# Two-layer transformer trunk with hybrid mixer, dense and mixture-of-experts feed-forward

A Trainium2 kernel in raw Bass, and a series of changes to it. Each change is traced through the code, then its result is given.

The kernel runs two transformer layers on 256 tokens: each layer has a mixer, then a feed-forward part, which is a dense SwiGLU in the first layer and eight experts with top-two routing in the second. SP streams weights through a ring of 7 slots, Pool makes constants and rotary embeddings, PE does the matmuls and transposes into the eight banks of `ps`, and ACT and DVE evacuate and combine them. In the expert loop DVE builds the selection matrices `gsel` and `gwsel`, PE gathers the tokens into banks 0 to 3, runs the expert and scatters its result into the same banks, and DVE adds these to `yacc`, which lies in `prob`. The engines are ordered by counting semaphores such as `sel_ready`, `gather_filled`, `scatter_filled` and `y_added`, whose waits in the loop are computed from the trip index `e`. After the loop `add_norm(3, parts)` reads `yacc`, normalises into `x`, and SP stores the output.

## The inputs

The reference program's inputs, by name, type and shape:

~~~text
x: float32 [1, 256, 1024]
c: float32 [1, 1024]
positions: int32 [1, 256]
w_mod: float32 [1024, 12288]
b_mod: float32 [12288]
w_in: float32 [2, 1024, 3576]
dsa_w_uk: float32 [2, 4, 64, 128]
dsa_w_uv: float32 [2, 4, 128, 64]
dsa_kv_norm: float32 [2, 128]
mlstm_conv_w: float32 [2, 4, 1024]
mlstm_conv_b: float32 [2, 1024]
mlstm_gate_b: float32 [2, 2, 4]
nsa_cmp_pos: float32 [2, 2, 32, 64]
nsa_cmp_w1: float32 [2, 2, 2048, 128]
nsa_cmp_w2: float32 [2, 2, 128, 64]
grp_norm: float32 [2, 1024]
w_out: float32 [2, 1024, 1024]
ln_g: float32 [2, 2, 1024]
ln_b: float32 [2, 2, 1024]
ffn_w_gate: float32 [1, 1024, 2816]
ffn_w_up: float32 [1, 1024, 2816]
ffn_w_down: float32 [1, 2816, 1024]
moe_router: float32 [1, 1024, 8]
moe_w_gate: float32 [1, 8, 1024, 3584]
moe_w_up: float32 [1, 8, 1024, 3584]
moe_w_down: float32 [1, 8, 3584, 1024]
~~~

## The kernel

This version passes the check below. Parts that the changes do not touch are left out, as marked.

~~~python
from contextlib import ExitStack
import numpy as np
import concourse.bass as bass
from concourse import mybir
F32 = mybir.dt.float32
I32 = mybir.dt.int32
U32 = mybir.dt.uint32
ALU = mybir.AluOpType
ACT = mybir.ActivationFunctionType
X = mybir.AxisListType.X
P = 128
D = 1024
T = 256
TILES = T // P
DEPTH = 2
KD = D // P
HEADS = 4
DH_V = 64
D_C = 128
DH_R = 32
DH_B = 128
DH_C = 64
K_SEL = T // 4
N_CMP = (T - 32) // 16 + 1
F_DENSE = 2816
F_EXP = 3584
EXPERTS = 8
ALPHA = (2 * DEPTH) ** 0.25
SCALE_A = (64 + DH_R) ** -0.5
SCALE_B = DH_B ** -0.5
SCALE_C = DH_C ** -0.5
NEG = -1e30
TAKEN = -3e38
TWO_PI = 2.0 * np.pi
RING = 7
SLOT = 3072
MODW = SLOT // KD
FC = 256
C_DENSE = F_DENSE // FC
C_EXP = F_EXP // FC
MOD_SLOTS = 3 * D // MODW
PROJ = [312, 384, 320, 384, 384, 384, 384, 384, 384, 256]
OFF = dict(qn=0, qr=256, ckv=384, kr=512, iq=544, ik=800, iw=864, mq=868, mk=1380, mv=1892, mi=2404,
           mf=2408, mo=2412, nq=2924, nkc=3180, nvc=3244, nks=3308, nvs=3372, nkw=3436, nvw=3500, ng=3564)
PICK = [("qr", 0, 128), ("kr", 0, 32), ("ckv", 0, 128), ("iw", 0, 4), ("mi", 0, 4), ("mf", 0, 4), ("ng", 0, 12),
# ... lines 46 to 49 left out
UNITS = [("A", 0), ("A", 1), ("S", 0), ("S", 1), ("W", 0), ("W", 1)]
FILL = [[(8 + 2 * n, 9 + 2 * n) for n in range(6)] + [(20, 21, 22, 23)],
# ... lines 52 to 99 left out
JOBS = plan_jobs()
SLOTS = plan_ring()
MOE0 = len(SLOTS)
assert MOE0 % RING == 0 and (2 * C_EXP) % RING == 0
def build_trunk(nc, dram, out):
# ... lines 105 to 108 left out
    with ExitStack() as ctx:
        def sb(name, shape, dt=F32):
            return ctx.enter_context(nc.sbuf_tensor(name, shape, dt))
        sems = {}
        def S(name):
            if name not in sems:
                sems[name] = ctx.enter_context(nc.semaphore(name))
            return sems[name]
# ... lines 117 to 147 left out
        ropeT = sb("ropeT", [P, 3, T])
        ones, before = ropeT[:, 0, 0:P], ropeT[:, 1, 0:P]
        ckvn = sb("ckvn", [P, TILES, D_C])
        ckvT = sb("ckvT", [P, T])
# ... lines 152 to 165 left out
        prob = sb("prob", [P, 2, HEADS, T])
        yacc = prob[:, :, :, :].rearrange("p a h t -> p a (h t)")
        r2 = sb("r2", [P, 3072])
        PTs = r2[:, 0:1024].rearrange("p (k n) -> p k n", k=2)
# ... lines 170 to 206 left out
        eps6 = sb("eps6", [P, 1])
        router = sb("router", [P, KD, EXPERTS])
        lg = sb("lg", [P, TILES, EXPERTS])
        top8 = sb("top8", [P, TILES, EXPERTS])
        idx8 = sb("idx8", [P, TILES, EXPERTS], U32)
        idxf = sb("idxf", [P, TILES, EXPERTS])
        w12 = sb("w12", [P, TILES, 2])
        oh = sb("oh", [P, 2, TILES, EXPERTS])
        routed = sb("routed", [P, TILES, EXPERTS])
        table = sb("table", [P, 2 * TILES, EXPERTS])
        now = sb("now", [P, 2 * TILES])
        flag = sb("flag", [1, EXPERTS], I32)
        modrow = nc.dram_tensor("modrow", (2 * DEPTH, 3 * D), F32)
        ps = ctx.enter_context(nc.psum_tensor("ps", [P, 8, 512], F32))
        GU, TB, XB, ACC = 0, 2, 3, 4
        def bank(*job):
            return ps[:, place[job][0], :]
        def full(eng, *job):
            b, use = place[job]
            eng.wait_ge(S(f"bank_full{b}"), use + 1)
        def emptied(*job):
            return S(f"bank_free{place[job][0]}")
        def copied(eng, *job):
            b, use = place[job]
            eng.wait_ge(S(f"bank_free{b}"), use + 1)
        def slot_full(eng, n, more=0):
            eng.wait_ge(S(f"slot_full{n % RING}"), 16 * (n // RING + 1) + more)
        def chain(eng, name):
            count = [0]
            def link(ins):
                count[0] += 1
                ins.then_inc(S(name), 1)
                eng.wait_ge(S(name), count[0])
            return link
        for b in range(8):
            S(f"bank_full{b}")
            S(f"bank_free{b}")
        for b in range(RING):
            S(f"slot_full{b}")
        block = ctx.enter_context(nc.Block())
        @block.sync
        def _(sp):
            src = {"mod": dram["mod"], "in": dram["w_in"], "w1": dram["w1"], "out": dram["w_out"], "ffn": dram["ffn"]}
            sp.dma_start(ccol[:, :], dram["c"]).then_inc(S("c_in"), 16)
            def load(n):
                if n >= RING:
                    last = SLOTS[n - RING][4]
                    if isinstance(last, int):
                        sp.wait_ge(S("down_done"), last + 1)
                    else:
                        full(sp, *last)
                if n < MOE0:
                    arr, l, col, w, _ = SLOTS[n]
                    a = src[arr]
                    if arr in ("mod", "ffn"):
                        s = a[col // SLOT]
                    elif arr == "in":
                        s = a[l, col * P:(col + w) * P].rearrange("(p n) -> p n", p=P)
                    else:
                        s = a[l, :, col:col + w]
                    sp.dma_start(ring[:, n % RING, 0:w], s).then_inc(S(f"slot_full{n % RING}"), 16)
                else:
                    sp.dma_start(ring[:, n % RING, :], dram["moe"][n - MOE0]).then_inc(S(f"slot_full{n % RING}"), 16)
            for n in range(MOE0 + RING):
                load(n)
                if n == 1:
                    sp.dma_start(x[:, :, :], dram["x"].rearrange("(t p) n -> p t n", p=P)).then_inc(S("x_in"), 16)
            def load_expert(e, q):
                sp.wait_ge(S("down_done"), (q - RING) // 2 + 1 + C_DENSE + C_EXP * e)
                sp.dma_start(ring[:, q % RING, :],
                             dram["moe"][bass.ds(e * (2 * C_EXP) + q, 1)].rearrange("a p n -> p (a n)")
                             ).then_inc(S(f"slot_full{q % RING}"), 16)
            with sp.Fori(0, EXPERTS - 1) as e:
                for q in range(RING, 2 * C_EXP + RING):
                    load_expert(e, q)
            for q in range(RING, 2 * C_EXP):
                load_expert(EXPERTS - 1, q)
            sp.wait_ge(S("x_done"), 2 * DEPTH)
            sp.dma_start(out.rearrange("(t p) n -> p t n", p=P), x[:, :, :]).then_inc(S("stored"), 16)
            sp.wait_ge(S("stored"), 16)
        @block.gpsimd
        def _(pool):
            link = chain(pool, "pool_order")
            g = nc.gpsimd
            g.memset(ident[:, :], 0.0)
            g.memset(cm[:, :], 0.0)
            g.memset(cmT[:, :], 0.0)
            g.memset(cmpa[:, :, :], 0.0)
            g.memset(cmpm[:, :, :], 1.0)
            g.memset(vbd[:, :, :], 0.0)
            g.memset(Pc[:, :, :, :], 0.0)
            link(g.memset(mvt[:, :, :, DH_B:DH_B + 1], 1.0))
            g.affine_select(out=ident[:, :], in_=ident[:, :], compare_op=ALU.not_equal, fill=1.0, base=0,
                            pattern=[[-1, P]], channel_multiplier=1)
            g.affine_select(out=cm[:, P:T], in_=cm[:, P:T], compare_op=ALU.is_ge, fill=NEG, base=0,
                            pattern=[[-1, P]], channel_multiplier=1)
            g.affine_select(out=cmT[:, 0:P], in_=cmT[:, 0:P], compare_op=ALU.is_ge, fill=NEG, base=0,
                            pattern=[[1, P]], channel_multiplier=-1)
            for m, fill in ((cmpa, NEG), (cmpm, 0.0)):
                ins = g.affine_select(out=m[:, :, :], in_=m[:, :, :], compare_op=ALU.is_ge, fill=fill, base=-31,
                                pattern=[[P, TILES], [-16, N_CMP]], channel_multiplier=1)
            ins.then_inc(S("consts"), 1)
            g.dma_start(bmod[:, :], dram["b_mod"]).then_inc(S("bmod_in"), 16)
            g.dma_start(pos[:, :], dram["positions"]).then_inc(S("pos_in"), 16)
            g.dma_start(freq[:, :], dram["inv_freq"].partition_broadcast(P)).then_inc(S("pos_in"), 16)
            g.dma_start(router[:, :, :], dram["router"]).then_inc(S("router_in"), 16)
            def load_small(l):
                g.dma_start(lw[:, :], dram["lw"][l]).then_inc(S("small_in"), 16)
                g.dma_start(gn[:, :], dram["grp_norm"][l].partition_broadcast(P)).then_inc(S("small_in"), 16)
                g.dma_start(kvn[:, :], dram["kv_norm"][l].partition_broadcast(P)).then_inc(S("small_in"), 16)
                g.dma_start(gbt[:, :], dram["gate_b"][l]).then_inc(S("small_in"), 16)
            def store_row(i):
                copied(pool, "row", i)
                half, part = divmod(i, 8)
                g.dma_start(modrow[half:half + 1, part * MODW:(part + 1) * MODW],
                            rowst[:, i % 2, :]).then_inc(S(f"row_stored{i % 2}"), 16)
            def load_mod(half):
                for i in range(2):
                    pool.wait_ge(S(f"row_stored{i}"), 64 * (half + 1))
                if half:
                    pool.wait_ge(S("u_done"), half)
                g.dma_start(modss[:, :, :].rearrange("p a n -> p (a n)"),
                            modrow[half, 0:2 * D].partition_broadcast(P)).then_inc(S("modss_in"), 16)
            def load_gate(half):
                if half:
                    pool.wait_ge(S("z_done"), half)
                g.dma_start(modg[:, :], modrow[half, 2 * D:3 * D].partition_broadcast(P)
                            ).then_inc(S("modg_in"), 16)
            def load_ln(half):
                g.dma_start(lnp, dram["ln"][half].partition_broadcast(P)).then_inc(S("ln_in"), 16)
            def rope(l):
                copied(pool, "A1_1", l)
                if l == 0:
                    pool.wait_ge(S("angles"), 1)
                if l > 0:
                    full(pool, "ropeT", l - 1)
                v = A1[:, :, 0:160].rearrange("p t (h r) -> p t h r", h=5)
                c5 = cs[:, :, :].unsqueeze(2).broadcast_to([P, TILES, 5, 16])
                s5 = sn[:, :, :].unsqueeze(2).broadcast_to([P, TILES, 5, 16])
                o1, o2 = rot[:, :, 0:5, 0:16], rot[:, :, 0:5, 16:32]
                g.tensor_tensor(o1, v[:, :, :, 0:16], c5, ALU.mult)
                link(g.tensor_tensor(rtmp[:, :, :, :], v[:, :, :, 16:32], s5, ALU.mult))
                g.tensor_tensor(o1, o1, rtmp[:, :, :, :], ALU.subtract)
                link(g.tensor_tensor(o2, v[:, :, :, 0:16], s5, ALU.mult))
                link(g.tensor_tensor(rtmp[:, :, :, :], v[:, :, :, 16:32], c5, ALU.mult))
                link(g.tensor_tensor(o2, o2, rtmp[:, :, :, :], ALU.add))
                for t in range(TILES):
                    last = g.tensor_copy(rot[:, t, 5:8, :], rot[:, t, 4:5, :].broadcast_to([P, 3, DH_R]))
                last.then_inc(S("rope_done"), 1)
            def gate_scans(l):
                pool.wait_ge(S("lse_done"), l + 1)
                g.memset(scanA[:, 0:P], 0.0)
# ... lines 359 to 370 left out
            for l in range(DEPTH):
# ... lines 372 to 391 left out
                if l + 1 < DEPTH:
                    load_small(l + 1)
            link(g.iota(iotai, pattern=[[1, T]], base=0, channel_multiplier=0))
            link(g.tensor_copy(iota, iotai))
            g.memset(ones, 1.0)
            link(g.memset(before, 1.0))
            g.affine_select(out=before, in_=before, compare_op=ALU.is_gt, fill=0.0, base=0,
                            pattern=[[1, P]], channel_multiplier=-1).then_inc(S("iota_ready"), 1)
        @block.tensor
        def _(pe):
# ... lines 402 to 404 left out
            def begin(*job):
                assert next(order) == job, job
                b, use = place[job]
                if use:
                    pe.wait_ge(S(f"bank_free{b}"), use)
                return ps[:, b, :]
            def end(ins, *job):
                ins.then_inc(S(f"bank_full{place[job][0]}"), 1)
            waited = set()
            def weights(arr, l, i):
                n = slot_of[arr, l][i]
                if n not in waited:
                    slot_full(pe, n)
                    waited.add(n)
                return ring[:, n % RING, :]
            def row(i):
                o = begin("row", i)
                w = weights("mod", 0, i).rearrange("p (k n) -> p k n", k=KD)
                for k in range(KD):
                    mm(o[0:1, 0:MODW], csil[:, k:k + 1], w[:, k, :], start=(k == 0), stop=False)
                end(mm(o[0:1, 0:MODW], ident[0:32, i:i + 1], bmod[:, :], start=False, stop=True), "row", i)
            def transposes(src, name, l, *tag):
                for t in range(TILES):
                    for kk in range(2):
                        o = begin(name, l, *tag, t, kk)
                        for i in range(4):
                            k = 4 * kk + i
                            ins = tr(o[:, i * P:(i + 1) * P], src[:, t, k * P:(k + 1) * P], ident[:, :])
                        end(ins, name, l, *tag, t, kk)
            def proj_rows(o, w, a, b, t):
                for k in range(KD):
                    ins = mm(o, uT[:, k, t * P:(t + 1) * P], w[:, k, a:b], start=(k == 0), stop=(k == KD - 1))
                return ins
            def proj_cols(o, w, a, b):
                for k in range(KD):
                    ins = mm(o, w[:, k, a:b], uT[:, k, :], start=(k == 0), stop=(k == KD - 1))
                return ins
# ... lines 442 to 450 left out
                def win(i):
                    return weights("in", l, i)[:, 0:KD * PROJ[i]].rearrange("p (k n) -> p k n", k=KD)
# ... lines 453 to 489 left out
                def mqk(i):
                    o = begin(f"mqk{i}", l)
                    for j in range(2):
                        b = 2 * i + j + 1
                        ins = proj_cols(o[:, j * T:(j + 1) * T], win(4 + b // 3), (b % 3) * P, (b % 3 + 1) * P)
                    end(ins, f"mqk{i}", l)
# ... lines 496 to 692 left out
                for job in JOBS[:JOBS.index(("uT", l, 1, 1, 1)) + 1]:
                    last_use[place[job][0]] = job
                for job in last_use.values():
                    copied(pe, *job)
            def swiglu(nb, chunks, first, slots):
                n0, more = slots
                for c in range(chunks + 1):
                    if c > 0:
                        pe.wait_ge(S("h_ready"), first + c)
                        for j in range(nb):
                            for b in range(2):
                                ins = tr(ps[:, TB, (2 * j + b) * P:(2 * j + b + 1) * P],
                                         hbuf[:, j, b * P:(b + 1) * P], ident[:, :])
                        ins.then_inc(S("hT_filled"), 1)
                    if c < chunks:
                        for s in range(2):
                            slot_full(pe, n0 + 2 * c + s, more)
                        for j in range(nb):
                            for k in range(KD):
                                w = ring[:, (n0 + 2 * c + k // 4) % RING, (k % 4) * 512:(k % 4 + 1) * 512]
                                ins = mm(ps[:, GU + j, :], uT[:, k, j * P:(j + 1) * P], w,
                                         start=(k == 0), stop=(k == KD - 1))
                        ins.then_inc(S("gu_filled"), 1)
                    if c > 0:
                        pe.wait_ge(S("hT_ready"), first + c)
                        for j in range(nb):
                            for b in range(2):
                                w = ring[:, (n0 + 2 * (c - 1) + b) % RING, 2048:3072]
                                for half in range(2):
                                    ins = mm(ps[:, ACC + 2 * j + half, :], hT[:, j, b, :],
                                             w[:, half * 512:(half + 1) * 512],
                                             start=(c == 1 and b == 0), stop=(c == chunks and b == 1))
                        ins.then_inc(S("down_done"), 1)
            def expert(e, nb):
                pe.wait_ge(S("sel_ready"), e + 1)
                for kp in range(4):
                    for i in range(2):
                        k = 2 * kp + i
                        for t in range(TILES):
                            ins = mm(ps[:, kp, i * T:i * T + nb * P], u[:, t, k * P:(k + 1) * P],
                                     gsel[:, t, 0:nb * P], start=(t == 0), stop=(t == 1))
                    ins.then_inc(S("gather_filled"), 1)
                pe.wait_ge(S("gather_ready"), 4 * e + 4)
                for j in range(nb):
                    for t in range(TILES):
                        ins = tr(ps[:, XB, j * T + t * P:j * T + (t + 1) * P], gwsel[:, t, j * P:(j + 1) * P],
                                 ident[:, :])
                ins.then_inc(S("gwT_filled"), 1)
                swiglu(nb, C_EXP, C_EXP * e + C_DENSE, (MOE0, 16 * (2 * C_EXP // RING) * e))
                pe.wait_ge(S("gwT_ready"), e + 1)
                pe.wait_ge(S("oe_ready"), e + 1)
                for t in range(TILES):
                    for half in range(2):
                        for j in range(nb):
                            ins = mm(ps[:, 2 * t + half, :], gwT[:, j, t * P:(t + 1) * P],
                                     oe[:, j, half * 512:(half + 1) * 512], start=(j == 0), stop=(j == nb - 1))
                        ins.then_inc(S("scatter_filled"), 1)
                pe.wait_ge(S("y_added"), 4 * e + 4)
            mixer(0)
            swiglu(2, C_DENSE, 0, (slot_of["ffn", 0][0], 0))
            mixer(1)
            pe.wait_ge(S("router_in"), 16)
            for t in range(TILES):
                for k in range(KD):
                    ins = mm(ps[:, XB, t * 8:(t + 1) * 8], uT[:, k, t * P:(t + 1) * P], router[:, k, :],
                             start=(k == 0), stop=(k == KD - 1))
            ins.then_inc(S("logits_filled"), 1)
            pe.wait_ge(S("routed_done"), 1)
            mm(ps[:, TB, 0:8], before[:, :], routed[:, 0, :], start=True, stop=True)
            mm(ps[:, TB, 8:16], ones[:, :], routed[:, 0, :], start=True, stop=False)
            mm(ps[:, TB, 8:16], before[:, :], routed[:, 1, :], start=False, stop=True)
            mm(ps[:, TB, 16:24], ones[:, :], routed[:, 0, :], start=True, stop=False)
            mm(ps[:, TB, 16:24], ones[:, :], routed[:, 1, :], start=False, stop=True).then_inc(S("slots_filled"), 1)
            pe.wait_ge(S("flag_ready"), 1)
            with pe.Fori(0, EXPERTS) as e:
                two = pe.value_load(flag[0:1, bass.ds(e, 1)], min_val=0, max_val=1)
                with pe.If(two > 0):
                    expert(e, 2)
                with pe.Else():
                    expert(e, 1)
        @block.scalar
        def _(act):
            link = chain(act, "act_order")
            a_ = nc.scalar.activation
            def copy(o, i):
                return a_(o, i, ACT.Copy)
            def row(i):
                full(act, "row", i)
                if i >= 2:
                    act.wait_ge(S(f"row_stored{i % 2}"), 16 * (i // 2))
                b = bank("row", i)
                copy(rowst[:, i % 2, :], b[0:1, 0:MODW]).then_inc(emptied("row", i), 1)
            def transposed(name, l, *tag):
                for t in range(TILES):
                    for kk in range(2):
                        job = (name, l, *tag, t, kk)
                        full(act, *job)
                        copy(uT[:, 4 * kk:4 * kk + 4, t * P:(t + 1) * P],
                             bank(*job).rearrange("p (k n) -> p k n", k=4)).then_inc(emptied(*job), 1)
            def mixer(l):
                if l == 0:
                    act.wait_ge(S("c_in"), 16)
                    a_(csil[:, :], ccol[:, :], ACT.Silu).then_inc(S("csil_done"), 1)
                    act.wait_ge(S("angle_folded"), 1)
                    a_(sn[:, :, :], ang[:, :, :], ACT.Sin)
                    a_(cs[:, :, :], ang2[:, :, :], ACT.Sin).then_inc(S("angles"), 1)
                    for i in range(8):
                        row(i)
                transposed("uT", l, 0)
                for t in range(2):
                    job = (f"A1_{t}", l)
                    full(act, *job)
                    copy(A1[:, t, :], bank(*job)[:, 0:312]).then_inc(emptied(*job), 1)
                job = ("iq", l)
                full(act, *job)
# ... lines 808 to 833 left out
                def mqk(i):
                    job = (f"mqk{i}", l)
                    full(act, *job)
                    if i == 0:
                        act.wait_ge(S("raw_padded"), l + 1)
                    copy(rawv[:, 2 * i:2 * i + 2, 3:3 + T], bank(*job).rearrange("p (b t) -> p b t", b=2)
                         ).then_inc(emptied(*job), 1)
                def relus(t):
                    for odd, name in enumerate(("lgE", "lgO")):
                        job = (f"{name}{t}", l)
                        full(act, *job)
                        if odd == 0 and t == 1:
                            act.wait_ge(S("rel_used"), 2 * l + 1)
                        n = (t + 1) * P
                        a_(rel[:, odd:odd + 3:2, 0:n], bank(*job).rearrange("p (b t) -> p b t", b=2)[:, :, 0:n],
                           ACT.Relu).then_inc(emptied(*job), 1)
# ... lines 850 to 902 left out
                def exps(n):
                    kind, t = UNITS[n]
                    m = (t + 1) * P
                    sc = SCALE_A if kind == "A" else SCALE_C
                    act.wait_ge(S("prob_ready"), 6 * l + n + 1)
                    for h in range(HEADS):
                        ins = a_(prob[:, n % 2, h, 0:m], prob[:, n % 2, h, 0:m], ACT.Exp, scale=sc,
                                 bias=mx[:, n, h:h + 1], accum_out=rs[:, n, h:h + 1])
                    ins.then_inc(S("exp_done"), 1)
# ... lines 912 to 954 left out
            def ln_root(i):
                act.wait_ge(S("var_ready"), i + 1)
                a_(lsd[:, :], mv2[:, :, 1], ACT.Sqrt, bias=eps5[:, :]).then_inc(S("std_ready"), 1)
            def swiglu(nb, chunks, first):
                for c in range(chunks + 1):
                    if c > 0:
                        act.wait_ge(S("hT_filled"), first + c)
                        copy(hT[:, 0:nb, :, :], ps[:, TB, 0:nb * 256].rearrange("p (j b s) -> p j b s", j=nb, b=2)
                             ).then_inc(S("hT_ready"), 1)
                    if c < chunks:
                        act.wait_ge(S("gu_filled"), first + c + 1)
                        a_(sgb[:, 0:nb, :], ps[:, GU:GU + nb, 0:FC], ACT.Silu).then_inc(S("silu_done"), 1)
            def expert(e, nb):
                for kp in range(4):
                    act.wait_ge(S("gather_filled"), 4 * e + kp + 1)
                    copy(uT[:, 2 * kp:2 * kp + 2, 0:nb * P],
                         ps[:, kp, :].rearrange("p (i s) -> p i s", i=2)[:, :, 0:nb * P]).then_inc(S("gather_ready"), 1)
                act.wait_ge(S("gwT_filled"), e + 1)
                copy(gwT[:, 0:nb, :], ps[:, XB, 0:nb * T].rearrange("p (j t) -> p j t", j=nb)).then_inc(S("gwT_ready"), 1)
                swiglu(nb, C_EXP, C_EXP * e + C_DENSE)
                act.wait_ge(S("down_done"), C_EXP * (e + 1) + C_DENSE)
                for j in range(nb):
                    for half in range(2):
                        ins = copy(oe[:, j, half * 512:(half + 1) * 512], ps[:, ACC + 2 * j + half, :])
                ins.then_inc(S("oe_ready"), 1)
# ... lines 980 to 986 left out
            act.wait_ge(S("flag_ready"), 1)
            with act.Fori(0, EXPERTS) as e:
                two = act.value_load(flag[0:1, bass.ds(e, 1)], min_val=0, max_val=1)
                with act.If(two > 0):
# ... lines 991 to 995 left out
        def _(dve):
# ... lines 997 to 1014 left out
            def modulate(half):
                dve.wait_ge(S("modss_in"), 16 * (half + 1))
                if half == 0:
                    dve.wait_ge(S("x_in"), 16)
                for t in range(TILES):
                    ins = stt(u[:, t, :], modss[:, 1, :], 1.0, x[:, t, :], ALU.add, ALU.mult)
                link(ins)
                for t in range(TILES):
                    ins = tt(u[:, t, :], u[:, t, :], modss[:, 0, :], ALU.add)
                ins.then_inc(S("u_done"), 1)
            def add_norm(half, parts):
                dve.wait_ge(S("modg_in"), 16 * (half + 1))
                for (t, h), (wait, y, give) in parts.items():
                    wait()
                    c = slice(h * 512, (h + 1) * 512)
                    ins = stt(u[:, t, c], modg[:, c], 1.0, y, ALU.add, ALU.mult)
                    if give is not None:
                        ins.then_inc(give, 1)
                if give is None:
                    link(ins)
                else:
                    copied(dve, "out", half // 2, 1, 1)
                for t in range(TILES):
                    ins = stt(x[:, t, :], x[:, t, :], ALPHA, u[:, t, :], ALU.mult, ALU.add)
                ins.then_inc(S("z_done"), 1)
                dve.wait_ge(S("z_done"), half + 1)
                for t in range(TILES):
                    for h in range(2):
                        ins = v.bn_stats(bst[:, t, h, :], x[:, t, h * 512:(h + 1) * 512])
                link(ins)
                for t in range(TILES):
                    ins = v.bn_aggr(mv2[:, t, :], bst[:, t, :, :])
                ins.then_inc(S("var_ready"), 1)
                dve.wait_ge(S("std_ready"), half + 1)
                link(v.reciprocal(lsd[:, :], lsd[:, :]))
                dve.wait_ge(S("ln_in"), 16 * (half + 1))
                for t in range(TILES):
                    ins = stt(x[:, t, :], x[:, t, :], mv2[:, t, 0:1], lnp[:, 0, :], ALU.subtract, ALU.mult)
                link(ins)
                for t in range(TILES):
                    ins = stt(x[:, t, :], x[:, t, :], lsd[:, t:t + 1], lnp[:, 1, :], ALU.mult, ALU.add)
                ins.then_inc(S("x_done"), 1)
                dve.wait_ge(S("x_done"), half + 1)
            def per_head(a, n, w):
                return a.unsqueeze(2).broadcast_to([P, n, w])
            def mixer(l):
# ... lines 1061 to 1089 left out
                for t in range(TILES):
# ... lines 1091 to 1100 left out
                    for _ in range(K_SEL // 8):
                        link(v.max(max8[:, :], s))
                        link(v.match_replace(s, max8[:, :], s, TAKEN))
                    link(tsc(s, s, TAKEN / 2, NEG, ALU.is_gt, ALU.mult))
                    link(tt(s, s, cm[:, T - n:T], ALU.add))
                for b in range(8):
# ... lines 1107 to 1200 left out
                for p in range(2):
                    job = (f"Mb{p}", l)
                    full(dve, *job)
                    b = bank(*job).rearrange("p (i t) -> p i t", i=2)
                    stt(Dm[:, 2 * p:2 * p + 2, 0:T], b, -1.0, cmT[:, :].unsqueeze(1).broadcast_to([P, 2, T]),
                        ALU.mult, ALU.add)
                    ins = stt(Dm[:, 2 * p:2 * p + 2, T:T + P], b[:, :, P:T], -1.0,
                              cmT[:, 0:P].unsqueeze(1).broadcast_to([P, 2, P]), ALU.mult, ALU.add)
                    ins.then_inc(emptied(*job), 1)
                for h in range(HEADS):
                    job = ("sM", l, h)
                    full(dve, *job)
                    dve.wait_ge(S("Dm_exp"), 4 * l + h + 1)
                    stt(Dm[:, h, :], bank(*job)[:, 0:384], SCALE_B, Dm[:, h, :], ALU.mult, ALU.mult
                        ).then_inc(emptied(*job), 1)
                copied(dve, "cT", l)
                for t in range(TILES):
                    for p in range(2):
                        job = ("hM", l, t, p)
                        full(dve, *job)
                        b = bank(*job)[:, 0:258].rearrange("p (i d) -> p i d", i=2)
                        link(v.tensor_copy(dn[:, 0:2], b[:, :, 128]))
                        link(stt(dn[:, 2:4], dn[:, 0:2], -1.0, dn[:, 0:2], ALU.mult, ALU.max))
                        link(tt(dn[:, 2:4], dn[:, 2:4], emc[:, 4 * t + 2 * p:4 * t + 2 * p + 2], ALU.max))
                        link(v.reciprocal(dn[:, 2:4], dn[:, 2:4]))
                        ins = tt(u[:, t, 256 + 256 * p:512 + 256 * p].rearrange("p (i d) -> p i d", i=2), b[:, :, 0:128],
                                 per_head(dn[:, 2:4], 2, 128), ALU.mult)
                        ins.then_inc(emptied(*job), 1)
                        copied(dve, *job)
                sq = prob[:, :, :, :].rearrange("p a h t -> p a (h t)")
                link(tt(sq, u[:, :, :], u[:, :, :], ALU.mult))
                link(v.tensor_reduce(ss[:, :, :], sq.rearrange("p a (g d) -> p a g d", d=64), X, ALU.add))
                link(tt(ssb[:, :, :], ss[:, :, 4:12:2], ss[:, :, 5:12:2], ALU.add))
                tsc(ss[:, :, 4:12].rearrange("p t (h i) -> p t h i", i=2),
                    ssb[:, :, :].unsqueeze(3).broadcast_to([P, TILES, 4, 2]), 0.5, None, ALU.mult
                    ).then_inc(S("ss_ready"), 1)
                dve.wait_ge(S("rms_ready"), l + 1)
                link(v.reciprocal(rstd[:, :, :], rstd[:, :, :]))
                y = u[:, :, :].rearrange("p a (g d) -> p a g d", d=64)
                link(tt(y, y, rstd[:, :, :].unsqueeze(3).broadcast_to([P, TILES, 16, 64]), ALU.mult))
                link(tt(u[:, :, :], u[:, :, :], gn[:, :].unsqueeze(1).broadcast_to([P, TILES, D]), ALU.mult))
                tt(u[:, :, 256:768], u[:, :, 256:768], mog[:, :, :], ALU.mult).then_inc(S("y_done"), 1)
                parts = {}
                for t in range(TILES):
                    for h in range(2):
                        job = ("out", l, t, h)
                        parts[t, h] = ((lambda job=job: full(dve, *job)), bank(*job), emptied(*job))
                add_norm(2 * l, parts)
                modulate(2 * l + 1)
            def swiglu(nb, chunks, first):
                for c in range(chunks):
                    dve.wait_ge(S("silu_done"), first + c + 1)
                    tt(hbuf[:, 0:nb, :], sgb[:, 0:nb, :], ps[:, GU:GU + nb, FC:2 * FC], ALU.mult
                       ).then_inc(S("h_ready"), 1)
            def expert(e, nb):
                v.tensor_copy(now[:, :], table[:, :, bass.ds(e, 1)].rearrange("p a b -> p (a b)")
                              ).then_inc(S("now_ready"), 1)
                dve.wait_ge(S("y_added"), 4 * e)
                dve.wait_ge(S("now_ready"), e + 1)
                for t in range(TILES):
                    tsc(gsel[:, t, 0:nb * P], iota[:, 0:nb * P], now[:, t:t + 1], None, ALU.is_equal)
                for t in range(TILES):
                    ins = tsc(gwsel[:, t, 0:nb * P], iota[:, 0:nb * P], now[:, t:t + 1], now[:, 2 + t:3 + t],
                              ALU.is_equal, ALU.mult)
                ins.then_inc(S("sel_ready"), 1)
                swiglu(nb, C_EXP, C_EXP * e + C_DENSE)
                for t in range(TILES):
                    for half in range(2):
                        i = 2 * t + half
                        dve.wait_ge(S("scatter_filled"), 4 * e + i + 1)
                        c = slice(half * 512, (half + 1) * 512)
                        tt(yacc[:, t, c], yacc[:, t, c], ps[:, i, :], ALU.add).then_inc(S("y_added"), 1)
            mixer(0)
            swiglu(2, C_DENSE, 0)
            parts = {}
            for t in range(TILES):
                for h in range(2):
                    parts[t, h] = ((lambda: dve.wait_ge(S("down_done"), C_DENSE)), ps[:, ACC + 2 * t + h, :], None)
            add_norm(1, parts)
            mixer(1)
            dve.wait_ge(S("logits_filled"), 1)
            link(v.tensor_copy(lg[:, :, :], ps[:, XB, 0:16].rearrange("p (t e) -> p t e", t=2)))
            for t in range(TILES):
                link(v.max(top8[:, t, :], lg[:, t, :]))
                link(v.max_index(idx8[:, t, :], top8[:, t, :], lg[:, t, :]))
            v.tensor_copy(idxf[:, :, :], idx8[:, :, :])
            tt(w12[:, :, 0], top8[:, :, 1], top8[:, :, 0], ALU.subtract).then_inc(S("gap_ready"), 1)
            dve.wait_ge(S("gap_ready"), 1)
            dve.wait_ge(S("iota_ready"), 1)
            for k in range(2):
                for t in range(TILES):
                    ins = tsc(oh[:, k, t, :], iota[:, 0:EXPERTS], idxf[:, t, k:k + 1], None, ALU.is_equal)
            link(ins)
            tt(routed[:, :, :], oh[:, 0, :, :], oh[:, 1, :, :], ALU.add).then_inc(S("routed_done"), 1)
            dve.wait_ge(S("gap_exp"), 1)
            link(tsc(w12[:, :, 0], w12[:, :, 1], 1.0, None, ALU.add))
            link(v.reciprocal(w12[:, :, 0], w12[:, :, 0]))
            link(tt(w12[:, :, 1], w12[:, :, 1], w12[:, :, 0], ALU.mult))
            for t in range(TILES):
                ins = tsc(oh[:, 0, t, :], oh[:, 0, t, :], w12[:, t, 0:1], None, ALU.mult)
            link(ins)
            for t in range(TILES):
                ins = stt(table[:, 2 + t, :], oh[:, 1, t, :], w12[:, t, 1:2], oh[:, 0, t, :], ALU.mult, ALU.add)
            link(ins)
            dve.wait_ge(S("slots_filled"), 1)
            link(stt(table[:, 0:2, :], ps[:, TB, 0:16].rearrange("p (t e) -> p t e", t=2), 1.0, routed[:, :, :],
                     ALU.add, ALU.mult))
            link(tsc(table[:, 0:2, :], table[:, 0:2, :], -1.0, None, ALU.add))
            link(v.memset(yacc, 0.0))
            tsc(flag[:, :], ps[0:1, TB, 16:24], ONE_BLOCK, None, ALU.is_gt).then_inc(S("flag_ready"), 1)
            dve.wait_ge(S("flag_ready"), 1)
            with dve.Fori(0, EXPERTS) as e:
                two = dve.value_load(flag[0:1, bass.ds(e, 1)], min_val=0, max_val=1)
                with dve.If(two > 0):
                    expert(e, 2)
                with dve.Else():
                    expert(e, 1)
            dve.wait_ge(S("y_added"), 4 * EXPERTS)
            parts = {(t, h): ((lambda: None), yacc[:, t, h * 512:(h + 1) * 512], None)
                     for t in range(TILES) for h in range(2)}
            add_norm(3, parts)
PI_1 = 6.28125
PI_2 = float(np.floor((TWO_PI - PI_1) * 2 ** 20) / 2 ** 20)
PI_PARTS = (PI_1, PI_2, TWO_PI - PI_1 - PI_2)
PI_IN = 3.1415925
ONE_BLOCK = 128.0
ORDER = (0, 2, 1, 3)
SHIFTS = [2 ** i for i in range(8)]
def pack(inputs):
    a = {k: np.asarray(v) for k, v in inputs.items()}
    L = DEPTH
    def swiglu(gate, up, down):
        n, f = gate.shape[0], gate.shape[2]
        c = f // FC
        out = np.empty((n, c, 2, P, SLOT), np.float32)
        gu = out[..., 0:2048].reshape(n, c, 2, P, 4, 2, FC)
        for j, w in enumerate((gate, up)):
            gu[:, :, :, :, :, j] = w.reshape(n, 2, 4, P, c, FC).transpose(0, 4, 1, 3, 2, 5)
        out[..., 0:2048] = gu.reshape(n, c, 2, P, 2048)
        out[..., 2048:] = down.reshape(n, c, 2, P, D)
        return out.reshape(n * c * 2, P, SLOT)
    cols = np.concatenate([OFF[n] + i + np.arange(w) for n, i, w in PICK])
    w = a["w_in"][:, :, cols].reshape(L, KD, P, -1)
    at, parts = 0, []
    for width in PROJ:
        parts.append(w[..., at:at + width].transpose(0, 2, 1, 3).reshape(L, -1))
        at += width
    w2, uk, uv = a["nsa_cmp_w2"], a["dsa_w_uk"], a["dsa_w_uv"]
    lw = [w2.transpose(0, 2, 1, 3).reshape(L, P, -1),
          uk.reshape(L, 2, 2, 64, D_C).transpose(0, 2, 3, 1, 4).reshape(L, P, -1),
          uv.transpose(0, 2, 1, 3).reshape(L, P, -1),
          a["mlstm_conv_w"].reshape(L, 4, 8, P).transpose(0, 3, 2, 1).reshape(L, P, -1),
          a["mlstm_conv_b"].reshape(L, 8, P).transpose(0, 2, 1),
          a["nsa_cmp_pos"].reshape(L, 2, 16, P).transpose(0, 3, 1, 2).reshape(L, P, -1)]
    return {
        "x": a["x"].reshape(T, D),
        "c": a["c"].reshape(KD, P).T,
        "positions": a["positions"].reshape(TILES, P).T,
        "inv_freq": np.float32(10000.0) ** (-np.arange(0, DH_R, 2, dtype=np.float32) / DH_R),
        "mod": a["w_mod"].reshape(KD, P, 32, MODW).transpose(2, 1, 0, 3).reshape(32, P, SLOT),
        "b_mod": a["b_mod"].reshape(32, MODW),
        "w_in": np.concatenate(parts, 1),
        "w1": a["nsa_cmp_w1"].reshape(L, 2, 16, P, P).transpose(0, 3, 1, 2, 4).reshape(L, P, -1),
        "lw": np.concatenate(lw, 2),
        "kv_norm": a["dsa_kv_norm"],
        "grp_norm": a["grp_norm"],
        "gate_b": a["mlstm_gate_b"].transpose(0, 2, 1),
        "ln": np.stack([a["ln_g"], a["ln_b"]], 2).reshape(2 * L, 2 * D),
        "w_out": a["w_out"].reshape(L, KD, P, D).transpose(0, 2, 1, 3).reshape(L, P, -1),
        "ffn": swiglu(a["ffn_w_gate"], a["ffn_w_up"], a["ffn_w_down"]),
        "router": a["moe_router"].reshape(KD, P, EXPERTS).transpose(1, 0, 2),
        "moe": swiglu(a["moe_w_gate"][0], a["moe_w_up"][0], a["moe_w_down"][0]),
    }
def kernel(**inputs):
    from concourse import bacc
    from concourse.bass_utils import run_bass_kernel_spmd
    nc = bacc.Bacc("TRN2", target_bir_lowering=False, num_devices=1)
    arrays, ins = {}, {}
    for name, a in pack(inputs).items():
        arrays[f"in_{name}"] = np.ascontiguousarray(a)
        ins[name] = nc.dram_tensor(f"in_{name}", a.shape, mybir.dt.from_np(a.dtype), kind="ExternalInput").ap()
    out = nc.dram_tensor("out_0", (T, D), F32, kind="ExternalOutput").ap()
    build_trunk(nc, ins, out)
    r = run_bass_kernel_spmd(nc, [arrays], core_ids=[0])
    return r.results[0]["out_0"].reshape(1, T, D)
~~~

## The check

Each version is built for the chip and then run in the instruction-level simulator with its race detector on. The run must end, and the outputs must be finite and agree with the reference within bounds. A version can fail by a data race (a PSUM bank conflict among them), a semaphore race, a deadlock, NaN or inf, wrong values, a read of memory that it has not written, or a refusal by the build. The simulator fills memory that was never written with NaN and refuses most reads of bytes that still belong to an earlier tile.

## Change 1, to the kernel above

~~~diff
--- before.py
+++ after.py
@@ -1315,7 +1315,7 @@
                     expert(e, 2)
                 with dve.Else():
                     expert(e, 1)
-            dve.wait_ge(S("y_added"), 4 * EXPERTS)
+            dve.wait_ge(S("y_added"), 4 * EXPERTS + 1)
             parts = {(t, h): ((lambda: None), yacc[:, t, h * 512:(h + 1) * 512], None)
                      for t in range(TILES) for h in range(2)}
             add_norm(3, parts)
~~~

The change raises by one the count of `y_added` for which DVE waits between the expert loop and the last `add_norm`. Two things are to be checked: whether the increments of `y_added` over the whole run reach `4 * EXPERTS + 1`, and whether every add into `yacc` is complete before `add_norm(3, parts)` reads it.

`y_added` is incremented by `tt(yacc[:, t, c], yacc[:, t, c], ps[:, i, :], ALU.add).then_inc(S("y_added"), 1)`. It stands under `for t in range(TILES)` and `for half in range(2)`, so one `expert` gives 2 × 2 = 4, in either arm of the `If`. `dve.Fori(0, EXPERTS)` makes 8 trips, so the count ends at 32. The memset of `yacc` goes through `link` and adds nothing to it. The changed line asks for `4 * EXPERTS + 1` = 33, and all the adds lie ahead of it on DVE's own queue.

At 32 every add into `yacc` has completed, so the data is ready, but DVE is parked in front of `add_norm(3, parts)` and never issues it.

ACT and SP wait on that call. The three earlier calls of `add_norm` brought `var_ready` and `x_done` to 3. ACT's `ln_root(3)` waits for `var_ready` at 4, and SP waits for `x_done` at `2 * DEPTH` = 4 before the store. Both fourth increments sit behind DVE's wait, so the run cannot end.

Verdict: it deadlocks.

Result: the version deadlocked.

~~~text
DeadlockException: Deadlock detected!
simulate(): machine quiescent with 6 timeline(s) still parked — deadlock:
  The program has branches, so an instruction said to be still to come may never run.
  Core 0: DVE is stuck at I-5688 (EventSemaphore, just before kernel.py:1030): y_added (Sem170) is 32 and must be >= 33. Everything found on this core that adds to it has run; DVE I-5683 (TensorTensor, kernel.py:1272) is the last in program order.
  Core 0: PE is stuck at I-5722 (EventSemaphore): barrier_Pool_Activation_PE_DVE_SP_release (Sem97) is 0 and must be >= 1. PL I-5729 (EventSemaphore) would add 4, but comes 1 instruction after I-5728, where PL is stuck.
[cut]
~~~

## Change 2, to the kernel above

~~~diff
--- before.py
+++ after.py
@@ -747,7 +747,7 @@
                             ins = mm(ps[:, 2 * t + half, :], gwT[:, j, t * P:(t + 1) * P],
                                      oe[:, j, half * 512:(half + 1) * 512], start=(j == 0), stop=(j == nb - 1))
                         ins.then_inc(S("scatter_filled"), 1)
-                pe.wait_ge(S("y_added"), 4 * e + 4)
+                pe.wait_ge(S("y_added"), 4 * e + 5)
             mixer(0)
             swiglu(2, C_DENSE, 0, (slot_of["ffn", 0][0], 0))
             mixer(1)
@@ -1255,7 +1255,7 @@
             def expert(e, nb):
                 v.tensor_copy(now[:, :], table[:, :, bass.ds(e, 1)].rearrange("p a b -> p (a b)")
                               ).then_inc(S("now_ready"), 1)
-                dve.wait_ge(S("y_added"), 4 * e)
+                dve.wait_ge(S("y_added"), 4 * e + 1)
                 dve.wait_ge(S("now_ready"), e + 1)
                 for t in range(TILES):
                     tsc(gsel[:, t, 0:nb * P], iota[:, 0:nb * P], now[:, t:t + 1], None, ALU.is_equal)
@@ -1306,7 +1306,7 @@
             link(stt(table[:, 0:2, :], ps[:, TB, 0:16].rearrange("p (t e) -> p t e", t=2), 1.0, routed[:, :, :],
                      ALU.add, ALU.mult))
             link(tsc(table[:, 0:2, :], table[:, 0:2, :], -1.0, None, ALU.add))
-            link(v.memset(yacc, 0.0))
+            v.memset(yacc, 0.0).then_inc(S("y_added"), 1)
             tsc(flag[:, :], ps[0:1, TB, 16:24], ONE_BLOCK, None, ALU.is_gt).then_inc(S("flag_ready"), 1)
             dve.wait_ge(S("flag_ready"), 1)
             with dve.Fori(0, EXPERTS) as e:
@@ -1315,7 +1315,7 @@
                     expert(e, 2)
                 with dve.Else():
                     expert(e, 1)
-            dve.wait_ge(S("y_added"), 4 * EXPERTS)
+            dve.wait_ge(S("y_added"), 4 * EXPERTS + 1)
             parts = {(t, h): ((lambda: None), yacc[:, t, h * 512:(h + 1) * 512], None)
                      for t in range(TILES) for h in range(2)}
             add_norm(3, parts)
~~~

The change makes the memset of `yacc` increment `y_added` instead of going through `link`, and raises the three printed waits on `y_added` by one. Two things are to be checked: whether each raised count is reached by increments that do not themselves depend on that wait, and whether the memset of `yacc` is complete before the first expert's adds read it.

The memset of `yacc` gives `y_added` its first count, and each `expert` adds 4 more. At DVE's head wait for expert `e` the increments already issued are 1 + 4·e, exactly `4 * e + 1`, and all come from instructions ahead of the wait. PE's `4 * e + 5` is 1 + 4·(e + 1). The last four of these, the adds of expert `e`, wait for `scatter_filled`, and PE issues those scatter matmuls before its wait. The wait after the loop asks for 33 = 1 + 8 × 4. No count depends on work behind its own wait.

For `e = 0` the head wait asks for 1. The adds of expert 0 are still behind it on DVE's queue, so the count of 1 can only be the memset's completion. The builds of `gsel`, `sel_ready`, PE's gather and scatter, and then the adds all follow.

The instruction next to the memset, `tsc(flag[:, :], ps[0:1, TB, 16:24], ONE_BLOCK, None, ALU.is_gt)`, touches `flag` and bank 2 of `ps`, not `yacc`, so it needs no `link` in front. `chain` counts a link and its increment together, so later links still match.

Verdict: it passes the check.

Result: the version passed the check.

## Change 3, to the kernel above

~~~diff
--- before.py
+++ after.py
@@ -1255,7 +1255,7 @@
             def expert(e, nb):
                 v.tensor_copy(now[:, :], table[:, :, bass.ds(e, 1)].rearrange("p a b -> p (a b)")
                               ).then_inc(S("now_ready"), 1)
-                dve.wait_ge(S("y_added"), 4 * e)
+                dve.wait_ge(S("y_added"), 4 * e + 1)
                 dve.wait_ge(S("now_ready"), e + 1)
                 for t in range(TILES):
                     tsc(gsel[:, t, 0:nb * P], iota[:, 0:nb * P], now[:, t:t + 1], None, ALU.is_equal)
~~~

The change raises by one the count of `y_added` for which DVE waits at the head of each `expert`. Two things are to be checked: whether `y_added` can reach `4 * e + 1` before DVE issues the adds of expert `e`, and whether `sel_ready` is still incremented in time for the gather matmuls of PE.

In the first trip `e` is 0, and the head wait asks for `y_added` ≥ 1. Before the loop `yacc` is cleared by `link(v.memset(yacc, 0.0))`, which increments the semaphore of the chain and not `y_added`. The increments of `y_added` stand on the adds at the end of `expert`, behind the head wait on the same DVE queue. The count is 0 when DVE reaches the wait.

DVE therefore stops before the two loops that fill `gsel` and `gwsel`, and the last of those instructions carries `sel_ready`. PE enters its own `expert` at `pe.wait_ge(S("sel_ready"), e + 1)`, needs 1 and sees 0, so no gather matmul is issued. ACT waits for `gather_filled` at `4 * e + kp + 1` = 1 and sees 0.

The circle closes on DVE. The first add waits for `scatter_filled` at 1, the scatter comes after PE's gather, the gather needs `sel_ready` at 1, and `sel_ready` lies behind a wait for an increment that this same add would make. The run deadlocks in the first expert.

Verdict: it deadlocks.

Result: the version deadlocked.

~~~text
DeadlockException: Deadlock detected!
simulate(): machine quiescent with 41 timeline(s) still parked — deadlock:
  core 0 I-3336: parked on DeviceAcquire { device: Engine { engine: PE, component: WAIT_STAGE }, role: OTHER, parts: DeviceParts { mask: 65535, mode: 0 } }
  core 0 I-3336: parked on SemWait { wait: SyncWait { sync_type: semaphore, id: 163, ant_name: Some("sel_ready"), wait_mode: sem_ge_reg, wait_value: None, wait_reg: Some("PE_tmp_3333") }, receive_overhead_ns: 29 }
  core 0 I-3337: parked on DeviceAcquire { device: Engine { engine: PE, component: WAIT_STAGE }, role: OTHER, parts: DeviceParts { mask: 65535, mode: 0 } }
  core 0 I-3338: parked on DeviceAcquire { device: Engine { engine: PE, component: WAIT_STAGE }, role: OTHER, parts: DeviceParts { mask: 65535, mode: 0 } }
[cut]
~~~

## Change 4, on top of change 2

~~~diff
--- before.py
+++ after.py
@@ -747,7 +747,7 @@
                             ins = mm(ps[:, 2 * t + half, :], gwT[:, j, t * P:(t + 1) * P],
                                      oe[:, j, half * 512:(half + 1) * 512], start=(j == 0), stop=(j == nb - 1))
                         ins.then_inc(S("scatter_filled"), 1)
-                pe.wait_ge(S("y_added"), 4 * e + 5)
+                pe.wait_ge(S("y_added"), 4 * e + 4)
             mixer(0)
             swiglu(2, C_DENSE, 0, (slot_of["ffn", 0][0], 0))
             mixer(1)
~~~

The change lowers PE's wait on `y_added` at the end of `expert` to `4 * e + 4`, while the memset of `yacc` still increments that semaphore. Two things are to be checked: whether DVE's last add has read bank 3 of `ps` before the next expert's gather overwrites it, and whether `sel_ready` reaches `e + 1` only after the preceding expert's adds are complete.

Bank 3 of `ps` is read by DVE's add with `i = 3`, and written in the next expert by the gather matmuls with `kp = 3`. With the memset counted, `y_added` is 1 + 4·e before the adds of expert `e`. PE's `4 * e + 4` is therefore met after only three of them, so this wait alone does not cover the add of bank 3. PE then enters the next trip, where `expert` starts with `pe.wait_ge(S("sel_ready"), e + 1)` in front of the first gather matmul.

DVE raises `sel_ready` by the last `gwsel` instruction, behind its head wait. For the trip after `e` that wait asks for 4·(e + 1) + 1 = 4·e + 5, which is the memset and all 4·(e + 1) adds. So the count PE needs for its gather exists only after the add of bank 3 has completed, and the bank is free.

After the trip `e = 7` there is no further gather. DVE's wait for `4 * EXPERTS + 1` = 33 counts the memset and all 32 adds, so `add_norm(3, parts)` reads a finished `yacc`.

Verdict: it passes the check.

Result: the version passed the check.

## Change 5, on top of change 2

~~~diff
--- before.py
+++ after.py
@@ -1255,7 +1255,7 @@
             def expert(e, nb):
                 v.tensor_copy(now[:, :], table[:, :, bass.ds(e, 1)].rearrange("p a b -> p (a b)")
                               ).then_inc(S("now_ready"), 1)
-                dve.wait_ge(S("y_added"), 4 * e + 1)
+                dve.wait_ge(S("y_added"), 4 * e)
                 dve.wait_ge(S("now_ready"), e + 1)
                 for t in range(TILES):
                     tsc(gsel[:, t, 0:nb * P], iota[:, 0:nb * P], now[:, t:t + 1], None, ALU.is_equal)
~~~

The change lowers DVE's wait on `y_added` at the head of `expert` to `4 * e`, while the memset of `yacc` still increments that semaphore. Two things are to be checked: whether the memset is complete before the first expert's adds into `yacc`, and whether each expert's last add is complete before DVE signals `sel_ready` for the next.

At `e = 0` the head wait asks for 0 and holds nothing. The memset of `yacc` is followed on DVE's queue by the `tsc` into `flag`, and DVE waits for that instruction's `flag_ready` before the loop. The VectorE page of the Trainium skill says that a read of what the DVE op just before wrote can be stale and that a semaphore removes this, and here DVE has waited for the completion of the `tsc`, which stands behind the memset in the same queue. The first add is issued long after, behind `now_ready` and `scatter_filled`.

For a later trip the head count `4 * e` is the memset, 4·(e − 1) adds and three adds of expert `e − 1`, so it leaves out the fourth. The copy into `now` stands behind that fourth add in the same queue, and `dve.wait_ge(S("now_ready"), e + 1)` waits for the copy to complete. `sel_ready` is signalled only after that wait.

PE covers bank 3 on its own side: its wait at the end of expert `e − 1` asks for 4·e + 1, the memset and all 4·e adds, before it goes on to the next gather. After the loop DVE waits for 33, which is every increment.

Verdict: it passes the check.

Result: the version passed the check.
